# A change to a kernel

A Trainium2 kernel in raw Bass. Each change is traced through the code before it is run; then its result is given, and at the end why.

## The inputs

From the reference program:

~~~python
D_MODEL = 1024
BATCH = 1
SEQ = 256
DEPTH = 2
N_MIXERS = 2
N_RWKV_LAYERS = (DEPTH + 1) // 2
N_GMLP_LAYERS = DEPTH // 2
N_MEM = 256
RWKV_HEAD = 64
RWKV_HEADS = D_MODEL // RWKV_HEAD
LORA_DECAY = 64
LORA_AAA = 64
LORA_GATE = 160
GN_EPS = 64e-5
GMLP_CHUNK = 128
GMLP_WIDTH = 2 * D_MODEL
GMLP_GROUP_DIM = 128
GMLP_GROUPS = GMLP_WIDTH // GMLP_GROUP_DIM
XATTN_HEADS = 4
XATTN_HEAD_DIM = D_MODEL // XATTN_HEADS
D_FF = 2816
RMS_EPS = 1e-6
N_A_LAYERS = DEPTH // 2
N_B_LAYERS = DEPTH - N_A_LAYERS
A_HEADS = 8
A_KEY_DIM = 128
A_VAL_DIM = D_MODEL // A_HEADS
A_FORGET_DIM = A_HEADS * A_KEY_DIM
A_VAL_WIDTH = A_HEADS * A_VAL_DIM
A_IN_WIDTH = 2 * A_FORGET_DIM + 2 * A_VAL_WIDTH
A_CHUNK = 64
B_WINDOWS = (128, 512, 2048)
B_DILATIONS = (1, 4, 16)
B_GROUPS = 3
B_HEADS = 16
B_HEAD_DIM = D_MODEL // B_HEADS
B_QKV_WIDTH = B_GROUPS * B_HEADS * B_HEAD_DIM
B_BLOCK = 128
NUM_BUCKETS = 32
MAX_DISTANCE = 2048
EPS = 1e-6
_drawn_inputs = setup_inputs
def setup_inputs(seed=0):
    out = dict(first_inputs(seed))
    for name, value in second_inputs(seed + 1).items():
        if name != "x":
            out[name + "_2"] = value
    return out
def setup_inputs(seed=0):
    import zlib
    import numpy as np
    out = dict(_drawn_inputs(seed))
    spreads = {}
    factors = {'mem_norm': 4.624,
     'xattn_norm': 7.285,
     'rwkv_w1': 3.633,
     'rwkv_w2': 3.595,
     'rwkv_k_k': 2.846,
     'rwkv_ln_b': 6.795,
     'gmlp_v_norm': 5.664,
     'k_gain_2': 4.108,
     'b_q_gain_2': 3.857}
    for name, (base, spread) in spreads.items():
        noise = np.random.default_rng([zlib.crc32(name.encode()), seed]).standard_normal(out[name].shape)
        drawn = base * np.exp(spread * noise) if base else spread * noise
        out[name] = __import__('jax').numpy.asarray(drawn.astype(out[name].dtype))
    for name, factor in factors.items():
        out[name] = (out[name] * factor).astype(out[name].dtype)
    return out
~~~

## The kernel

This version passes the check below. Parts that the changes do not touch are left out, as marked.

~~~python
from contextlib import ExitStack
import math
import numpy as np
import concourse.bass as bass
from concourse import mybir
F32 = mybir.dt.float32
F32R = mybir.dt.float32r
I32 = mybir.dt.int32
ALU = mybir.AluOpType
ACT = mybir.ActivationFunctionType
AX = mybir.AxisListType
P = 128
T = 256
D = 1024
NC = D // P
F = 2816
FC = F // P
RING = 4
ENTRY_BANKS = (6, 7)
WIDE = FC // 2
EPS = 1e-6
KB = 1024
class Steps:
# ... lines 24 to 29 left out
    def wait(self, eng, label):
        eng.wait_ge(self.sem, self.counts.get(label, 1))
# ... lines 32 to 38 left out
    at, out = 0, {}
# ... lines 40 to 51 left out
COL, N_COLS = pack_columns(VECTORS)
LORA_W, LORA_A, LORA_G = 64, 64, 160
CHUNK = 64
HEAD = 64
GROUPS = 3
WINDOWS, DILATIONS = (128, 512, 2048), (1, 4, 16)
BUCKETS, MAX_DISTANCE = 32, 2048
REACH = 3 * P
NEG = -1e30
def square_masks():
# ... lines 62 to 65 left out
    for lv in range(6):
        b = 1 << lv
        m[f"pair{lv}"] = (r // (2 * b) == c // (2 * b)) & (r % (2 * b) < b) & (c % (2 * b) >= b)
# ... lines 69 to 79 left out
MASKS = ["identity", "ones", "head_ones", "strict", "incl", "causal"] + [f"pair{lv}" for lv in range(7)] + ["pair0_lower", "reset"]
# ... lines 81 to 94 left out
def plan(blocks):
    st = []
    for b in blocks:
        if b.startswith("ffn"):
            st.append(Stage(f"ffn_in{b[3]}", 2 * FC, 1, 8))
            st.append(Stage(f"ffn_out{b[3]}", NC, 2, WIDE))
        elif b == "mem":
            st.append(Stage("mem_kv", 2 * NC, 1, 8))
        elif b == "rwkv":
            st.extend(Stage(f"rwkv_{x}", NC, 1, 8) for x in "rkv")
            if "mem" in blocks:
                st.append(Stage("mem_kv", 2 * NC, 1, 8))
            st.append(Stage("rwkv_o", NC, 1, 8))
        elif b.startswith("xattn"):
            st.extend(Stage(f"{b}_{x}", NC, 1, 8) for x in "qo")
        elif b == "gmlp":
            st.append(Stage("gmlp_uv", 4 * NC, 1, 8))
            st.append(Stage("gmlp_o", NC, 2, 8))
        elif b == "hgrn":
            st.extend(Stage(f"hgrn_{x}", NC, 1, 8) for x in "qfigo")
        elif b == "dil":
            st.extend(Stage(f"dil_{x}{g}", NC, 1, 8) for x in "kqv" for g in range(GROUPS))
            st.append(Stage("dil_o", NC, 1, 8))
    seen, out = set(), []
    for s in st:
        if s.name not in seen:
            seen.add(s.name)
            out.append(s)
    base, row = 0, {8: 0, WIDE: 0}
# ... lines 124 to 127 left out
    for s, nxt in zip(out, out[1:] + [None]):
        s.ahead = nxt.width if nxt else 0
    return out, base, row
BLOCKS = ["ffn0", "rwkv", "mem", "xattn0", "ffn1", "ffn2", "gmlp", "xattn1", "ffn3", "final",
          "ffn4", "hgrn", "ffn5", "ffn6", "dil", "ffn7"]
GAIN_OF = {"ffn0": "ffn1_norm0", "rwkv": "mix_norm0", "xattn0": "xattn_norm0", "ffn1": "ffn2_norm0",
# ... lines 134 to 139 stand in the diff
        assert stage.iters == 2
        body(0, stage.width)
        between()
        body(1, stage.ahead)
        return
    full = stage.iters if stage.ahead == stage.width else stage.iters - 1
    if full > 1:
        with eng.Fori(start, full) as i:
# ... lines 148 to 154 left out
class Resources:
    def __init__(self, nc, ctx, io, counts):
        self.nc, self.io = nc, io
        def sb(name, shape, dt=F32):
            return ctx.enter_context(nc.sbuf_tensor(name, shape, dt))
        def sem(name):
            return ctx.enter_context(nc.semaphore(name))
        self.raw = sb("raw", [P, RING, WIDE * P])
        self.hi = sb("hi", [P, RING, WIDE * P], F32R)
        self.lo = sb("lo", [P, RING, WIDE * P], F32R)
        self.X = sb("X", [P, NC, T])
        self.R = sb("R", [P, T])
        self.STD = sb("STD", [P, T])
        self.SQSUM = sb("SQSUM", [P, T])
        self.SQ = sb("SQ", [P, 2, T])
        self.vec = sb("vec", [P, N_COLS])
        self.cols = sb("cols", [P, ONE_HOT + 15])
        self.masks = sb("masks", [P, len(MASKS), P])
# ... lines 173 to 180 stand in the diff
        self.memv = self.at("memv", 24 * KB, [P, 2, D])
        self.Kh = self.at("Kh", 16 * KB, [P, NC, T], F32R)
        self.Kl = self.at("Kl", 24 * KB, [P, NC, T], F32R)
        self.RKV = self.at("RKV", 84 * KB, [P, T])
        self.gate = self.at("gate", 32 * KB, [P, 2, T])
        self.sgate = self.at("sgate", 34 * KB, [P, 2, T])
# ... lines 187 to 194 stand in the diff
        self.hi_ready = sem("hi_ready")
        self.lo_ready = sem("lo_ready")
        self.slab_used = sem("slab_used")
        self.banks_freed = sem("banks_freed")
        self.h_hi, self.h_lo = sem("h_hi_ready"), sem("h_lo_ready")
# ... lines 200 to 215 left out
        self.out_stored = sem("out_stored")
        self.pe_done = Steps(sem("mixer_products"), counts.setdefault("mixer_products", {}))
        self.act_done = Steps(sem("mixer_activations"), counts.setdefault("mixer_activations", {}))
        self.dve_done = Steps(sem("mixer_vectors"), counts.setdefault("mixer_vectors", {}))
        self.pool_done = Steps(sem("mixer_pool"), counts.setdefault("mixer_pool", {}))
# ... lines 221 to 226 stand in the diff
        i = MASKS.index(name)
        return self.masks[:, i, :] if n == 1 else self.masks[:, i:i + n, :]
    def v1(self, name, c):
        return self.vec[:, COL[name] + c:COL[name] + c + 1]
    def col(self, i):
        return self.cols[:, i:i + 1]
class Shared:
# ... lines 234 to 240 left out
    def act_hi(self, act, s, q, width, turn):
# ... lines 242 to 247 left out
        act.activation(k.hi[:, q, :w], k.raw[:, q, :w], ACT.Copy).then_inc(k.hi_ready, 1)
    def dve_lo(self, dve, s, q, width):
# ... lines 250 to 254 left out
        dve.tensor_tensor(k.lo[:, q, :w], k.raw[:, q, :w], k.hi[:, q, :w].bitcast(F32),
                          ALU.subtract).then_inc(k.lo_ready, 1)
    def sp_stage(self, sp, st):
        k = self.k
        src, w = (k.io["w8"], 8 * P) if st.width == 8 else (k.io["w11"], WIDE * P)
        def body(i, shift):
            for q in range(RING):
# ... lines 262 to 264 left out
                sp.dma_start(k.raw[:, q, :w], src[bass.ds(st.row + shift + RING * i + q, 1), :, :].rearrange(
# ... lines 266 to 289 left out
        for kc in chunks:
# ... lines 291 to 304 left out
    def keys_hi(self, act, c):
        k = self.k
        act.activation(k.Kh[:, c, :], k.X[:, c, :], ACT.Copy, scale=k.v1("kv_norm", c)).then_inc(k.kv_hi, 1)
    def keys_lo(self, dve, c):
        k = self.k
        dve.wait_ge(k.kv_hi, c + 1)
        dve.scalar_tensor_tensor(k.Kl[:, c, :], k.X[:, c, :], k.v1("kv_norm", c), k.Kh[:, c, :].bitcast(F32),
                                 ALU.mult, ALU.subtract).then_inc(k.kv_lo, 1)
    def act_stage(self, act, st, follow=None, between=None, split_first=False):
# ... lines 314 to 322 left out
    def pe_stage(self, pe, st, moving, ready, between=None, after_first=None, rest=False, chunks_first=False, pair=False, entry=False):
# ... lines 324 to 342 left out
        def body(i, skip=0, parted=False):
            for q in range(skip, RING):
                s, kg = st.base + RING * i + q, q % st.per_tile
                pe.wait_ge(k.lo_ready, s + 1)
                if kg == 0:
                    pe.wait_ge(k.banks_freed, s + 1)
                out = k.bank[q - kg][:, :T]
                for kc in range(st.width):
                    if q < st.per_tile:
                        ready(kg, kc)
                    xh, xl = moving(kg, kc)
                    wh, wl = (w[:, q, kc * P:(kc + 1) * P] for w in (k.hi, k.lo))
                    first, last = kg == kc == 0, kg == st.per_tile - 1 and kc == st.width - 1
# ... lines 356 to 386 left out
        elif rest:
            with pe.Fori(1, st.iters) as i:
                body(i)
        elif entry:
# ... lines 391 to 394 left out
            self.norm(pe, "pe")
            self.pe_slab(pe, st.base + 3, k.bank[3], h, chunks=range(NC // 2, NC), first=False, spare=RING)
            for q, b in enumerate(ENTRY_BANKS):
# ... lines 398 to 401 left out
        elif after_first:
            first_pair(after_first)
            if pair:
                return
            body(0, 2, parted=True)
            with pe.Fori(1, st.iters) as i:
                body(i)
        else:
# ... lines 410 to 425 stand in the diff
        if scaled:
            dve.wait_ge(k.rstd_ready, self.norm_n["dve"])
        def body(i, ahead):
            for q in range(RING):
                s = st.base + RING * i + q
# ... lines 431 to 434 left out
                    ins = dve.tensor_tensor(dest(i, q), k.bank[q][:, :T], k.R[:], ALU.mult)
                else:
                    ins = dve.tensor_copy(dest(i, q), k.bank[q][:, :T])
                ins.then_inc(k.banks_freed, 1)
                self.dve_lo(dve, s + RING, q, ahead)
# ... lines 440 to 451 stand in the diff
                eng.activation(k.SQ[:, c % 2, :], src[:, c, :], ACT.Square).then_inc(k.sq_ready, 1)
# ... lines 453 to 460 stand in the diff
                    if self.norm_n["dve"]:
                        eng.wait_ge(k.ss_ready, self.norm_n["dve"])
                    ins = eng.tensor_copy(k.SQSUM[:], k.SQ[:, 0, :])
                else:
                    eng.wait_ge(k.sq_added, nq)
                    ins = eng.tensor_tensor(k.SQSUM[:], k.SQSUM[:], k.SQ[:, c % 2, :], ALU.add)
                ins.then_inc(k.sq_added, 1)
    def prep_all(self, eng, e, src, gain, split=True, square=True, wait=None):
        for c in range(NC):
            self.prep(eng, e, src, gain, c, split, square, wait)
# ... lines 471 to 474 left out
    def act_resid(self, act, st, gain, keys=False):
        k, split = self.k, gain not in UNSPLIT
        for c in range(NC):
            if c == NC - 1 and gain == "mix_norm0":
# ... lines 479 to 482 left out
            if gain:
                self.prep(act, "act", k.X, gain, c, split,
# ... lines 485 to 487 left out
            for kg in range(st.per_tile if st.per_tile > 1 else 0):
                w = st.width if s + kg + RING < st.base + st.slabs else st.ahead
                self.act_hi(act, s + kg + RING, (s + kg) % RING, w, (s + kg) // RING + 1)
        if gain:
            self.prepped("act", split)
            if gain != "mix_norm0":
                act.preload_act_table(ACT.Sqrt)
    def dve_resid(self, dve, st, coef, gain, keys=False):
        k, split = self.k, gain not in UNSPLIT
        late = st.per_tile == 1
        def prepare(c):
            dve.wait_ge(k.banks_freed, RING + st.base + (c + 1) * st.per_tile)
            self.prep(dve, "dve", k.X, gain, c, split)
        for c in range(NC):
# ... lines 502 to 505 left out
            if gain and late and c:
                prepare(c - 1)
            if gain and (c == NC - 1 or not late):
# ... lines 509 to 511 left out
            for kg in range(st.per_tile):
                w = st.width if s + kg + RING < st.base + st.slabs else st.ahead
                self.dve_lo(dve, s + kg + RING, (s + kg) % RING, w)
        if gain:
            self.prepped("dve", split)
    def norm(self, eng, e, then=None):
        k, n = self.k, self.norm_n[e]
        if e == "pe":
            self.square_n["pe"] += NC
            if not n:
                eng.wait_ge(k.norm_constants_loaded, 16 * 2)
            eng.wait_ge(k.sq_added, self.square_n["pe"])
            eng.matmul(k.bank[4][:, :T], k.ones, k.SQSUM[:], start=True, stop=True).then_inc(k.ss_ready, 1)
        elif e == "act":
            eng.wait_ge(k.ss_ready, n + 1)
            if n:
                eng.wait_ge(k.rstd_ready, n)
            eng.activation(k.STD[:], k.bank[4][:, :T], ACT.Sqrt, bias=k.col(C_EPS), scale=1.0 / D).then_inc(k.std_ready, 1)
            if then:
                eng.preload_act_table(then)
        else:
            eng.wait_ge(k.std_ready, n + 1)
            eng.reciprocal(k.R[:], k.STD[:]).then_inc(k.rstd_ready, 1)
        self.norm_n[e] += 1
    def norm_exp(self, eng, e):
        k, n = self.k, self.norm_n[e]
        if e == "act":
            eng.wait_ge(k.ss_ready, n + 1)
            eng.activation(k.STD[:], k.bank[4][:, :T], ACT.Ln, bias=k.col(C_EPS), scale=1.0 / D).then_inc(k.std_ready, 1)
            eng.wait_ge(k.std_ready, n + 1)
            eng.activation(k.R[:], k.STD[:], ACT.Exp, scale=-0.5).then_inc(k.rstd_ready, 1)
        self.norm_n[e] += 1
class FeedForward:
    def __init__(self, sh, name, order, nxt, keys_next=False, keys_now=False):
# ... lines 546 to 562 stand in the diff
        sh.norm(act, "act", ACT.Silu)
        if self.keys_now:
            sh.keys_hi(act, NC - 1)
        def body(i, ahead, split_before=False):
            for j in range(2):
                m, s = 2 * i + j, st.base + RING * i + 2 * j
                g = FC * self.n + m
                turn = st.base // RING + i + 1
                act.wait_ge(k.gate_scaled, g + 1)
                act.wait_ge(k.a_ready, g + 1)
                act.activation(k.sgate[:, j, :], k.gate[:, j, :], ACT.Silu).then_inc(k.silu_done, 1)
                if not (split_before and j == 0):
# ... lines 575 to 581 stand in the diff
            run(act, st, body, start=1)
        else:
            run(act, st, body)
        sh.act_resid(act, self.st_out, self.next_gain, self.keys_next)
    def dve(self, dve):
        sh, k, st = self.sh, self.k, self.st_in
        sh.norm(dve, "dve")
# ... lines 589 to 592 left out
        def body(i, ahead, split_before=False, entry_banks=False):
            for j in range(2):
                m, s = 2 * i + j, st.base + RING * i + 2 * j
                g = FC * self.n + m
# ... lines 597 to 605 left out
                dve.wait_ge(k.silu_done, g + 3)
                dve.wait_ge(k.banks_freed, RING + s + 2)
                dve.wait_ge(k.al_ready, g + 1)
                dve.tensor_tensor(k.act32[:, j, :], k.sgate[:, j, :], k.up[:, j, :], ALU.mult).then_inc(k.a_ready, 1)
                if not (split_before and j == 0):
# ... lines 611 to 618 stand in the diff
            body(1, st.width, entry_banks=True)
            run(dve, st, body, start=2)
        else:
            run(dve, st, body)
        sh.dve_resid(dve, self.st_out, 0.5, self.next_gain, self.keys_next)
class Memory:
    def __init__(self, sh):
        self.sh, self.k, self.st = sh, sh.k, sh.stage["mem_kv"]
        k = sh.k
        self.M = k.at("mem_x", 88 * KB, [P, NC, T])
        self.VT = k.at("mem_vt", k.A0 + 8 * KB, [P, NC, T])
    def pe_half(self, pe, i):
        sh, k, n = self.sh, self.k, self.sh.split_n["pe"]
        s, half = i // 2, i % 2
        sh.pe_slab(pe, self.st.base + s, k.bank[s], lambda kc: (k.Hh[:, kc, :], k.Hl[:, kc, :]),
                   (lambda kc: pe.wait_ge(k.h_lo, n + kc + 1)) if s == 0 else None, chunks=range(4 * half, 4 * half + 4),
                   first=half == 0, whole=half == 1, spare=RING)
    def pe_rest(self, pe):
        sh = self.sh
        sh.split_n["pe"] += NC
        sh.pe_stage_h(pe, self.st, rest=True)
# ... lines 640 to 647 left out
    def load(self, eng, half):
        sl = slice(NC // 2 * half, NC // 2 * (half + 1))
        eng.dma_start(self.M[:, sl, :], self.k.io["mem"][:, sl, :]).then_inc(self.k.mem_loaded[half], 16)
# ... lines 651 to 658 left out
        st = self.st
        self.sh.act_hi(act, st.base + s + RING, s % RING, st.width if s + RING < st.slabs else st.ahead, (st.base + s) // RING + 1)
    def dve_slab(self, dve, s):
        sh, k, st = self.sh, self.k, self.st
        at, q = st.base + s, s % RING
# ... lines 664 to 669 left out
    def act_values(self, act):
        k = self.k
        for b in range(4):
            k.pe_done.wait(act, f"mem.vt{b}")
            src = k.bank[4 + b][:].rearrange("p (c h j) -> p c h j", c=2, h=2)
            dst = k.memv[:, :, 2 * b * P:(2 * b + 2) * P].rearrange("p h (c j) -> p c h j", c=2)
            k.act_done.done(act.activation(dst, src, ACT.Copy), f"mem.v{b}")
class CrossAttention:
    HEADS, DH = 4, 256
    def __init__(self, sh, name, nxt):
        self.sh, self.k, self.name, self.next_gain = sh, sh.k, name, nxt
        self.sq, self.so = sh.stage[f"{name}_q"], sh.stage[f"{name}_o"]
        k = sh.k
        a, n = k.A0, name
# ... lines 684 to 688 left out
        self.st = k.at(n + "st", a + 32 * KB, [P, 4, 4, 2])
    def pe(self, pe):
        sh, k, n = self.sh, self.k, self.name
        sh.pe_first_stage(pe, self.sq)
# ... lines 693 to 731 left out
        sh.pe_stage(pe, self.so, lambda kg, kc: (self.Oh[:, kc, :], self.Ol[:, kc, :]),
                    lambda kg, kc: k.dve_done.wait(pe, f"{n}.ol{kc // 2}"))
    def act(self, act):
        sh, k, n = self.sh, self.k, self.name
        sh.norm(act, "act", ACT.Exp)
        sh.act_stage(act, self.sq)
        def exponentials(h):
# ... lines 739 to 741 left out
            for half in range(2):
                ins = act.activation(self.E[:, h % 2, half, :], k.bank[4 + h % 2][:, half * T:(half + 1) * T], ACT.Exp,
                                     bias=self.st[:, h, 1, half:half + 1], scale=1.0 / 16,
# ... lines 745 to 747 left out
        for h in range(self.HEADS):
# ... lines 749 to 753 left out
            k.act_done.done(act.activation(self.ET[:, h % 2, :], k.bank[6][:], ACT.Copy), f"{n}.et{h}")
            k.pe_done.wait(act, f"{n}.o{h}")
            out = self.Oh[:, 2 * h:2 * h + 2, :].rearrange("p c t -> p (c t)")
            k.act_done.done(act.activation(out, k.bank[7][:], ACT.Copy), f"{n}.oh{h}")
        sh.act_resid(act, self.so, self.next_gain)
    def dve(self, dve):
        sh, k, n = self.sh, self.k, self.name
        sh.norm(dve, "dve")
        sh.dve_project(dve, self.sq, lambda i, q: self.Q[:, bass.ds(RING * i + q, 1), :].rearrange("p a t -> p (a t)"))
        def maximum(h):
            k.pe_done.wait(dve, f"{n}.s{h}")
            src = k.bank[4 + h % 2][:].rearrange("p (b m) -> p b m", b=2)
            k.dve_done.done(dve.tensor_reduce(self.st[:, h, 0, :], src, AX.X, ALU.max), f"{n}.max{h}")
            k.dve_done.wait(dve, f"{n}.max{h}")
            k.dve_done.done(dve.tensor_scalar(self.st[:, h, 1, :], self.st[:, h, 0, :], -1.0 / 16, None, ALU.mult), f"{n}.nmax{h}")
        def low(h):
            k.act_done.wait(dve, f"{n}.oh{h}")
            k.dve_done.done(dve.tensor_tensor(self.Ol[:, 2 * h:2 * h + 2, :].rearrange("p c t -> p (c t)"), k.bank[7][:],
                                              self.Oh[:, 2 * h:2 * h + 2, :].rearrange("p c t -> p (c t)").bitcast(F32),
                                              ALU.subtract), f"{n}.ol{h}")
# ... lines 774 to 787 left out
class GatedMlp:
    G = 16
    def __init__(self, sh, name, nxt):
        self.sh, self.k, self.next_gain = sh, sh.k, nxt
        self.uv, self.so = sh.stage["gmlp_uv"], sh.stage["gmlp_o"]
        k, a = sh.k, sh.k.A0
# ... lines 794 to 807 left out
    def pe(self, pe):
        sh, k, G = self.sh, self.k, self.G
        sh.pe_first_stage(pe, self.uv, pair=True)
        def slab(s):
            sh.pe_slab(pe, self.uv.base + s, k.bank[s % RING], lambda kc: (k.Hh[:, kc, :], k.Hl[:, kc, :]), spare=RING)
# ... lines 813 to 847 left out
        sh.pe_stage(pe, self.so, lambda kg, kc: (self.Gh[:, 8 * kg + kc, :], self.Gl[:, 8 * kg + kc, :]),
                    lambda kg, kc: k.dve_done.wait(pe, f"g.gl{(8 * kg + kc) // 2}"))
    def act(self, act):
        sh, k, st, G = self.sh, self.k, self.uv, self.G
        act.dma_start(self.WS[:], k.io["ws"]).then_inc(k.mixer_loads, 16)
        act.dma_start(self.BS[:], k.io["bs"].partition_broadcast(P)).then_inc(k.mixer_loads, 16)
        sh.norm(act, "act", ACT.Gelu_apprx_tanh)
# ... lines 855 to 865 left out
        def deviation():
            act.preload_act_table(ACT.Sqrt)
            k.pe_done.wait(act, "g.ss")
            k.act_done.done(act.activation(k.STD[:], k.bank[4][:, :T], ACT.Sqrt, bias=k.col(C_EPS), scale=1.0 / (2 * D)), "g.std")
            act.preload_act_table(ACT.Gelu_apprx_tanh)
        def turned(b):
            k.pe_done.wait(act, f"g.vt{b}")
            out = self.VT[:, 4 * b:4 * b + 4, :].rearrange("p a d -> p (a d)")
            k.act_done.done(act.activation(out, k.bank[5 + b % 2][:], ACT.Copy), f"g.vt{b}")
        def product(b):
            k.dve_done.wait(act, f"g.usv{b}")
            k.act_done.done(act.activation(self.Gh[:, 2 * b:2 * b + 2, :], self.U[:, 2 * b:2 * b + 2, :], ACT.Copy), f"g.gh{b}")
# ... lines 878 to 881 left out
        for u in range(G):
# ... lines 883 to 888 left out
            for b in self.PRODUCTS.get(u - 1, ()):
                product(b)
        for u in range(G - 1, G + 1):
            for b in self.PRODUCTS.get(u, ()):
# ... lines 893 to 895 left out
    def dve(self, dve):
        sh, k, st, G = self.sh, self.k, self.uv, self.G
        sh.norm(dve, "dve")
# ... lines 899 to 912 left out
        def scale(g):
            v = self.V[:, g, :]
            k.dve_done.done(dve.scalar_tensor_tensor(v, v, k.v1("v_norm", g), self.RV[:], ALU.mult, ALU.mult), f"g.vn{g}")
# ... lines 916 to 928 left out
        def low(b):
            k.act_done.wait(dve, f"g.gh{b}")
            k.dve_done.done(dve.tensor_tensor(self.Gl[:, 2 * b:2 * b + 2, :], self.U[:, 2 * b:2 * b + 2, :],
                                              self.Gh[:, 2 * b:2 * b + 2, :].bitcast(F32), ALU.subtract), f"g.gl{b}")
# ... lines 933 to 940 left out
        for u in range(G):
# ... lines 942 to 946 left out
            if 0 <= u - 2 < 8:
                scale(2 * (u - 2))
                scale(2 * (u - 2) + 1)
            if 0 <= u - 6 < 8:
                mixed(u - 6)
            for b in self.PRODUCTS.get(u, ()):
                product(b)
            for b in self.PRODUCTS.get(u - 1, ()):
# ... lines 955 to 957 left out
class FinalNorm:
    def __init__(self, sh, name, nxt):
        self.sh, self.k, self.next_gain = sh, sh.k, nxt
    def pe(self, pe):
        self.sh.norm(pe, "pe")
        self.sh.pe_keep_awake(pe, 13, self.k.ones)
    def act(self, act):
        k = self.k
        self.sh.norm(act, "act")
        self.sh.prep_all(act, "act", k.X, self.next_gain, wait=lambda c: act.wait_ge(k.x_scaled, c + 1))
    def dve(self, dve):
        k = self.k
        self.sh.norm(dve, "dve")
        dve.wait_ge(k.rstd_ready, self.sh.norm_n["dve"])
        for c in range(NC):
            dve.scalar_tensor_tensor(k.X[:, c, :], k.X[:, c, :], k.v1("final_norm", c), k.R[:],
# ... lines 974 to 976 left out
class Hgrn2:
    H = 8
    def __init__(self, sh, name, nxt):
        self.sh, self.k, self.next_gain = sh, sh.k, nxt
        k, a = sh.k, sh.k.A0
        def big(n, offset, dt=F32):
            return k.at("h" + n, offset, [P, NC, T], dt)
        self.Q, self.CUM, self.K, self.V, self.G = (big(n, a + 8 * KB * j) for j, n in enumerate(("Q", "CUM", "K", "V", "G")))
# ... lines 985 to 987 left out
        self.S = k.at("hS", 24 * KB, [P, 2 * self.H, P])
        self.SX = k.at("hSX", 32 * KB, [P, self.H, P])
# ... lines 990 to 992 left out
        self.scaled = [n for n, s in enumerate(self.STEPS) if s != "diagonal"]
# ... lines 994 to 997 left out
    def subtract(self, eng, done, n):
        k, s, a, i = self.k, self.STEPS[n], self.level(n), self.scaled.index(n)
        if i >= 3:
            before = self.scaled[i - 3]
            k.pe_done.wait(eng, f"h.gram{before}.{self.quarters(before) - 1}")
# ... lines 1003 to 1010 left out
        done.done(eng.tensor_tensor(out, cum, ref, ALU.subtract), f"h.d{n}")
    def gram_bank(self, n, b):
        return self.k.bank[b + 4 * (n % 2 if n else 1)]
    def pe(self, pe):
        sh, k, H = self.sh, self.k, self.H
        sh.pe_first_stage(pe, sh.stage["hgrn_q"])
        for x in "fi":
            sh.pe_stage_h(pe, sh.stage[f"hgrn_{x}"])
# ... lines 1019 to 1055 left out
        for j in range(NC):
            sh.pe_slab(pe, g + j, k.bank[j % RING], lambda kc: (k.Hh[:, kc, :], k.Hl[:, kc, :]), spare=RING)
# ... lines 1058 to 1070 left out
        for b in range(4):
            bank = k.bank[4 + b]
            k.dve_done.wait(pe, f"h.take{last}.{b}")
            for j in range(2):
                h = 2 * b + j
                v0, v1 = self.VT[:, 0, h * P:(h + 1) * P], self.VT[:, 1, h * P:(h + 1) * P]
# ... lines 1077 to 1079 left out
                ins = pe.matmul(o1, v1, self.S[:, 2 * h + 1, :], start=False, stop=True)
# ... lines 1081 to 1084 left out
        sh.pe_stage(pe, sh.stage["hgrn_o"], lambda kg, kc: (self.Oh[:, kc, :], self.Ol[:, kc, :]),
                    lambda kg, kc: k.dve_done.wait(pe, f"h.ol{kc // 2}"), chunks_first=True)
    def act(self, act):
        sh, k, H = self.sh, self.k, self.H
        d = lambda ins, label: k.act_done.done(ins, label)
        sh.norm(act, "act", ACT.Exp)
        C = self.C
        k.dve_done.wait(act, "h.lbd")
        d(act.activation(C[:, 2:4, :], C[:, 0:2, :], ACT.Exp), "h.lbe")
        st = sh.stage["hgrn_q"]
        def silu(i, q):
            act.wait_ge(k.banks_freed, RING + st.base + RING * i + q + 1)
            a = self.Q[:, bass.ds(RING * i + q, 1), :].rearrange("p a t -> p (a t)")
            act.activation(a, a, ACT.Silu).then_inc(k.proj_act, 1)
        def decays(n):
            s, a = self.STEPS[n], self.level(n)
            k.dve_done.wait(act, f"h.d{n}")
            if s == "cross":
                right, left, src = a[:, :, P:], a[:, :, :P], self.CUM[:, :, P:]
            else:
                v = a[:].rearrange("p c (n b) -> p (c n) b", b=2 << s)
                right, left, src = v[:, :, 1 << s:], v[:, :, :1 << s], v[:, :, 1 << s:]
            d(act.activation(right, src, ACT.Exp), f"h.er{n}")
            if s != 0:
                d(act.activation(left, left, ACT.Exp, scale=-1.0), f"h.el{n}")
        def log_decay(h):
            s = self.LV[1][:, h, :]
            d(act.activation(s, s, ACT.Ln, bias=C[:, 6, h:h + 1], scale=C[:, 7, h:h + 1]), f"h.lnf{h}")
        def scale_key(h):
            s = self.K[:, h, :]
            d(act.activation(s, s, ACT.Copy, scale=C[:, 7, h:h + 1]), f"h.k{h}")
# ... lines 1116 to 1118 left out
        sh.act_stage(act, st, silu, split_first=True)
# ... lines 1120 to 1122 left out
        for j in range(NC):
            split("i", j)
            if j == 0:
                d(act.activation(self.K[:], self.CUM[:], ACT.Sigmoid, scale=-1.0), "h.nsig")
# ... lines 1127 to 1135 left out
        for j in range(NC):
            split("g", j)
            if j == 1:
                for b in range(4):
                    k.pe_done.wait(act, f"h.vt{b}")
                    dst = self.VT[:, :, 2 * b * P:(2 * b + 2) * P].rearrange("p h (c j) -> p c h j", c=2)
                    d(act.activation(dst, k.bank[4 + b][:].rearrange("p (c h j) -> p c h j", c=2, h=2), ACT.Copy), f"h.vt{b}")
# ... lines 1143 to 1149 left out
        for t in range(6):
# ... lines 1151 to 1154 left out
            if 1 <= t < 5:
# ... lines 1156 to 1158 left out
                d(act.activation(r, k.bank[4 + b][:].rearrange("p (h t) -> p h t", h=2), ACT.Ln, bias=k.col(C_EPS), scale=1.0 / P),
                  f"h.oln{b}")
                k.act_done.wait(act, f"h.oln{b}")
                d(act.activation(r, r, ACT.Exp, scale=-0.5), f"h.ors{b}")
            if t >= 2:
                b = t - 2
                k.dve_done.wait(act, f"h.o32{b}")
                d(act.activation(self.Oh[:, 2 * b:2 * b + 2, :], self.Y[:, 2 * b:2 * b + 2, :], ACT.Copy), f"h.oh{b}")
        sh.act_resid(act, sh.stage["hgrn_o"], self.next_gain)
    def dve(self, dve):
        sh, k, H, C = self.sh, self.k, self.H, self.C
# ... lines 1170 to 1172 left out
        sh.norm(dve, "dve")
        l0, l1 = (k.vec[:, COL[n]:COL[n] + NC] for n in ("lb0", "lb1"))
        d(dve.tensor_tensor(C[:, 4, :], l0, l1, ALU.max), "h.lbm")
        d(dve.tensor_tensor(C[:, 0, :], l0, C[:, 4, :], ALU.subtract), "h.lb0")
        d(dve.tensor_tensor(C[:, 1, :], l1, C[:, 4, :], ALU.subtract), "h.lbd")
# ... lines 1178 to 1183 left out
        def project(x, dst):
            sh.dve_project(dve, sh.stage[f"hgrn_{x}"],
                           lambda i, q: dst[:, bass.ds(RING * i + q, 1), :].rearrange("p a t -> p (a t)"))
# ... lines 1187 to 1200 left out
        def take(n, quarters=range(4)):
            s = self.STEPS[n]
            for b in quarters:
# ... lines 1204 to 1207 left out
                else:
                    out, m = self.S[:, 4 * b:4 * b + 4, :], bcast(k.mask("identity" if s == "diagonal" else f"pair{s}"), 4)
# ... lines 1210 to 1230 left out
        for j in range(NC):
# ... lines 1232 to 1237 left out
            if j == 6:
                k.dve_done.wait(dve, f"h.cum{H - 1}.1")
                self.subtract(dve, k.dve_done, 0)
        for j in range(NC):
            slab("g", self.G, j)
            if j == 0:
                dve.wait_ge(k.proj_act, NC)
                k.act_done.wait(dve, f"h.k{H - 1}")
                multiply(0)
            if j == 1:
                self.subtract(dve, k.dve_done, 1)
# ... lines 1249 to 1254 left out
            if j == 6:
                self.subtract(dve, k.dve_done, 2)
        last = len(self.STEPS) - 1
        for n in range(2, last - 1):
            multiply(n)
            self.subtract(dve, k.dve_done, self.scaled[self.scaled.index(n) + 1])
# ... lines 1261 to 1264 left out
        for t in range(7):
            if t < 4:
# ... lines 1267 to 1270 left out
                k.dve_done.done(dve.scalar_tensor_tensor(self.Y[:, sl, :], k.bank[4 + t][:].rearrange("p (h t) -> p h t", h=2),
                                                         k.v1("a_out_gain", 0), self.G[:, sl, :], ALU.mult, ALU.mult), f"h.yg{t}")
# ... lines 1273 to 1278 left out
            if t >= 3:
# ... lines 1280 to 1282 left out
                k.dve_done.done(dve.tensor_tensor(self.Ol[:, sl, :], self.Y[:, sl, :], self.Oh[:, sl, :].bitcast(F32), ALU.subtract),
                                f"h.ol{b}")
        sh.dve_resid(dve, sh.stage["hgrn_o"], 1.0, self.next_gain)
class Dilated:
    FIRST, ORDER = (tuple((x, g) for x in order for g in range(GROUPS)) for order in ("kqv", "qkv"))
    def __init__(self, sh, name, nxt):
        self.sh, self.k, self.next_gain = sh, sh.k, nxt
        k, a = sh.k, sh.k.A0
# ... lines 1291 to 1300 left out
        self.S = k.at("dS", a + 27 * KB, [P, 2, 9, P])
        self.st = k.at("dst", a + 37 * KB, [P, 4, 2, 2])
# ... lines 1303 to 1312 left out
        self.bias = nc.dram_tensor("dil_bias", (48, REACH), F32).ap()
        self.loads = 32 + k.loads_before
        k.loads_before += 32
    def order(self, c):
        return self.ORDER if c else self.FIRST
    def slab(self, c, x, g):
        return self.base + 9 * c + self.order(c).index((x, g))
# ... lines 1320 to 1334 left out
    def sp(self, sp):
        sh, k = self.sh, self.k
        for c in range(NC):
            for x, g in self.order(c):
# ... lines 1339 to 1341 left out
    def pe(self, pe):
        sh, k = self.sh, self.k
        n = sh.split_n["pe"]
        sh.split_n["pe"] += NC
        for c in range(NC):
            for i, (x, g) in enumerate(self.order(c)):
                s = self.slab(c, x, g)
                if x == "q":
                    sh.pe_slab(pe, s, self.bank(s), lambda kc: (k.Hh[:, kc, :], k.Hl[:, kc, :]),
                               (lambda kc: pe.wait_ge(k.h_lo, n + kc + 1)) if c == g == 0 else None)
# ... lines 1352 to 1357 left out
                if c == 0 and i == 1:
                    sh.norm(pe, "pe")
# ... lines 1360 to 1381 left out
        sh.pe_slab(pe, s, k.bank[0], moving, ready, chunks=early, whole=False)
# ... lines 1383 to 1387 left out
        sh.pe_slab(pe, s, k.bank[0], moving, ready, chunks=late, first=False, whole=False)
# ... lines 1389 to 1409 left out
    def pe_values(self, pe, c):
# ... lines 1411 to 1415 left out
        first, rest = (k.bank[b] for b in self.value_banks(c))
        for half in range(2):
            for g in range(GROUPS):
                j = GROUPS * half + g
                out = first[:, j * P:(j + 1) * P] if j < 4 else rest[:, (j - 4) * P:(j - 3) * P]
# ... lines 1421 to 1450 left out
    def pe_transposes(self, pe, c, half):
# ... lines 1452 to 1456 left out
        for n, (b, j) in enumerate(places):
# ... lines 1458 to 1473 left out
    def act(self, act):
        sh, k = self.sh, self.k
# ... lines 1476 to 1478 left out
        for c in range(NC):
            for i, (x, g) in enumerate(self.order(c)):
                s = self.slab(c, x, g)
                sh.act_hi(act, s + RING, s % RING, 8, s // RING + 1)
                if c == 0 and i == 1:
                    k.pe_done.wait(act, "d.bias")
                    d(act.activation(self.BR[:], k.bank[7][:48, :REACH], ACT.Copy), "d.bias")
                    k.act_done.wait(act, "d.bias")
                    act.dma_start(self.bias, self.BR[:]).then_inc(k.mixer_stores, 16)
                    sh.norm(act, "act")
                    act.preload_act_table_set("natural_log_exp_and_others")
                    act.wait_ge(k.rstd_ready, sh.norm_n["act"])
                    d(act.activation(self.RR[:], k.R[:, ::-1], ACT.Copy), "d.rr")
# ... lines 1492 to 1525 left out
    def act_load(self, act, c):
# ... lines 1527 to 1529 left out
        for e in range(2):
            src = bass.AP(self.bias.tensor, (2 * c + e) * REACH, [[1, P], [16 * REACH, GROUPS], [1, T]])
            act.dma_start(self.B[c % 2][:, e], src).then_inc(k.pair_loaded[c % 2], 16)
# ... lines 1533 to 1538 left out
    def act_key_scales(self, act, c):
# ... lines 1540 to 1542 left out
        k.act_done.done(act.activation(self.RK[:, :2, :].rearrange("p g t -> p (g t)"), k.bank[5][:], ACT.Ln, bias=eps,
                                       scale=1.0 / HEAD), f"d.lk{c}")
        k.act_done.done(act.activation(self.RK[:, 2, :], k.bank[6][:, :T], ACT.Ln, bias=eps, scale=1.0 / HEAD), f"d.lk{c}")
        k.act_done.wait(act, f"d.lk{c}")
        k.act_done.done(act.activation(self.RK[:], self.RK[:], ACT.Exp, scale=-0.5), f"d.rk{c}")
    def act_query_scales(self, act, c):
# ... lines 1549 to 1551 left out
        k.act_done.done(act.activation(r, k.bank[7][:, :12], ACT.Ln, bias=k.col(C_EPS), scale=1.0 / HEAD), f"d.lq{c}")
        k.act_done.wait(act, f"d.lq{c}")
        k.act_done.done(act.activation(r, r, ACT.Exp, scale=-0.5), f"d.rq{c}")
    def act_values(self, act, c):
        k = self.k
        k.pe_done.wait(act, f"d.vt{c}")
        first, rest = (k.bank[b] for b in self.value_banks(c))
        flat = self.VT[:].rearrange("p h g f -> p (h g f)")
        k.act_done.done(act.activation(flat[:, :512], first[:], ACT.Copy), f"d.vt{c}")
        k.act_done.done(act.activation(flat[:, 512:], rest[:, :T], ACT.Copy), f"d.vt{c}")
# ... lines 1562 to 1568 left out
    def act_probabilities(self, act, c, half):
        k, at = self.k, self.block(half, 0, 0)
        k.pe_done.wait(act, f"d.t{c}.{half}")
        for b, n in self.turned_banks(c, half):
            k.act_done.done(act.activation(self.PT[:, at:at + n, :], k.bank[b][:, :n * P].rearrange("p (a t) -> p a t", a=n),
                                           ACT.Copy), f"d.pt{c}.{half}")
# ... lines 1575 to 1579 left out
    def act_heads(self, act, c):
        k = self.k
        k.pe_done.wait(act, f"d.o{c}.0")
        k.act_done.done(act.activation(self.out(self.Oh, c), self.turned(), ACT.Copy), f"d.oh{c}")
    def dve(self, dve):
        sh, k = self.sh, self.k
        d = lambda ins, label: k.dve_done.done(ins, label)
        kg, qg = (k.vec[:, COL[n]:COL[n] + GROUPS] for n in ("k_gain", "q_gain"))
# ... lines 1588 to 1667 left out
class Rwkv7:
# ... lines 1669 to 1674 left out
        self.sh, self.k, self.next_gain = sh, sh.k, nxt
        k = sh.k
        self.st = {x: sh.stage[f"rwkv_{x}"] for x in "rkvo"}
        def big(n, kb, dt=F32):
            return k.at("r" + n, kb * KB, [P, NC, T], dt)
        self.H, self.DX = big("H", 0), big("DX", 8)
# ... lines 1681 to 1684 left out
        self.R, self.K, self.V, self.SIG, self.A, self.G = (big(n, kb) for n, kb in
            (("R", 72), ("K", 80), ("V", 48), ("SIG", 88), ("A", 96), ("G", 56)))
# ... lines 1687 to 1725 left out
    def sp(self, sp):
        k = self.k
        for dst, src in ((self.W1[:], k.io["lora_w1"]), (self.A1[:], k.io["lora_a1"]), (self.LOWER[:], k.io["lower"]),
                         (self.G1[:, :, :P], k.io["lora_g1"][:, :, :P])):
            sp.dma_start(dst, src).then_inc(k.mixer_loads, 16)
# ... lines 1731 to 1733 left out
    def pe(self, pe):
        sh, k, st = self.sh, self.k, self.st
# ... lines 1736 to 1738 left out
        def project(x, between=None):
            hi, lo = self.split[x]
            sh.pe_stage(pe, st[x], lambda kg, kc: (hi[:, kc, :], lo[:, kc, :]),
                        lambda kg, kc: k.dve_done.wait(pe, f"r.rlo{kc}" if x == "r" else f"r.{x}lo"), between,
# ... lines 1743 to 1758 left out
        for pair in range(4):
# ... lines 1760 to 1772 left out
        for j in range(2):
            for pair in range(4):
                if not j:
                    k.act_done.wait(pe, f"r.l2{4 + pair}")
# ... lines 1777 to 1796 left out
        sh.pe_stage(pe, st["o"], lambda kg, kc: (self.Oh[:, kc, :], self.Ol[:, kc, :]),
                    lambda kg, kc: k.dve_done.wait(pe, f"r.ol{kc}"))
# ... lines 1799 to 1822 left out
        k, sh, base = self.k, self.sh, self.st["v"].base
# ... lines 1824 to 1847 left out
        k, sh, c = self.k, self.sh, NC - 1
# ... lines 1849 to 2004 left out
    def pe_after(self, pe, c):
        k, z, AR = self.k, c % 2, self.ar(c)
        AX, VT, BKT, LN, MQ = self.AX[z], self.VT[z], self.BKT[z], self.LN[z], self.MQ[z]
# ... lines 2008 to 2099 left out
    def act(self, act):
        sh, k, st = self.sh, self.k, self.st
        d = lambda ins, label: k.act_done.done(ins, label)
        load = lambda dst, src: act.dma_start(dst, src).then_inc(k.mixer_loads, 16)
# ... lines 2104 to 2107 left out
        for pair in range(4):
# ... lines 2109 to 2126 left out
        for n in range(12):
            kind, pair = ("wa"[n % 2], n // 2) if n < 8 else ("g", n - 8)
# ... lines 2129 to 2189 left out
    def act_round(self, act, n):
# ... lines 2191 to 2193 left out
        after, before, pre, post = 0 <= a < NC, 0 <= b < NC, p < NC, 0 <= o < NC
# ... lines 2195 to 2257 left out
        if before:
            k.pe_done.wait(act, f"r.t2{b}")
            src = k.bank[6][:].rearrange("p (k h f) -> p h k f", k=2, h=2)
# ... lines 2261 to 2266 left out
        sh, k, st = self.sh, self.k, self.st
# ... lines 2268 to 2498 left out
        sh, k, st = self.sh, self.k, self.st
# ... lines 2500 to 2564 left out
def make_blocks(sh, blocks):
    out, n_ffn = [], 0
    flow = [b for b in blocks if b != "mem"]
    for n, b in enumerate(flow):
        nxt = flow[n + 1] if n + 1 < len(flow) else None
        gain = "final_norm" if nxt == "final" else GAIN_OF.get(nxt)
# ... lines 2571 to 2580 left out
        sh = Shared(k, blocks)
# ... lines 2582 to 2584 left out
        sh.memory = memory
# ... lines 2586 to 2670 left out
def lay_out(a, blocks):
# ... lines 2672 to 2707 left out
    ffn = [(a["ffn1_w_in"][0], a["ffn1_w_out"][0]), (a["ffn2_w_in"][0], a["ffn2_w_out"][0]),
# ... lines 2709 to 2712 left out
    for st in plan(blocks)[0]:
# ... lines 2714 to 2737 left out
def kernel(**inputs):
# ... lines 2739 to 2742 left out
    for _ in range(2):
        nc = bacc.Bacc("TRN2", target_bir_lowering=False, num_devices=1)
        io = {n: nc.dram_tensor(f"in_{n}", x.shape, F32, kind="ExternalInput").ap() for n, x in arrays.items()}
        io["out"] = nc.dram_tensor("out_x", (P, NC, T), F32, kind="ExternalOutput").ap()
# ... lines 2747 to 2749 left out
~~~

## The check

Each version is built for the chip and then run in the instruction-level simulator with its race detector on. The run must end, and the outputs must be finite and agree with the reference within bounds. A version can fail by a data race, a semaphore race, a deadlock, NaN or inf, wrong values, a read of memory that it has not written, or a refusal by the build. The simulator fills memory that was never written with NaN and refuses most reads of bytes that still belong to an earlier tile.

## Change 1, to the kernel above

~~~diff
--- before.py
+++ after.py
@@ -134,6 +134,8 @@
            "ffn2": "ffn1_norm1", "gmlp": "mix_norm1", "xattn1": "xattn_norm1", "ffn3": "ffn2_norm1",
            "ffn4": "norm_gain00", "hgrn": "norm_gain01", "ffn5": "norm_gain02",
            "ffn6": "norm_gain10", "dil": "norm_gain11", "ffn7": "norm_gain12"}
+PHASE_H = ((32, 32), (96, 96), (64, 0), (0, 64), (32, 96), (0, 32), (96, 32), (64, 32))
+PHASE_A = ((64, 96), (0, 96), (32, 0), (64, 64), (32, 64), (96, 0), (96, 64), (0, 0))
 UNSPLIT = ("final_norm", "mix_norm0")
 def run(eng, stage, body, between=None, start=0):
     if between:
@@ -173,8 +175,8 @@
         self.sel = sb("sel", [P, NC * 16])
         self.base = -(-nc.sbuf_base // 64) * 64
         self.room = nc.sbuf_usable_end - self.base
-        self.arena = sb("arena", [P, (self.room - 128) // 4])
-        self.limit = self.room - 128
+        self.arena = sb("arena", [P, (self.room - 64) // 4])
+        self.limit = self.room
         self.Hh = self.at("Hh", 0, [P, NC, T], F32R)
         self.Hl = self.at("Hl", 8 * KB, [P, NC, T], F32R)
         self.memk = self.at("memk", 16 * KB, [P, NC, T])
@@ -187,8 +189,13 @@
         self.up = self.at("up", 36 * KB, [P, 2, T])
         self.act32 = self.at("act32", 38 * KB, [P, 2, T])
         self.A0 = 40 * KB
-        self.Ah = self.at("Ah", self.A0, [P, FC, T], F32R)
-        self.Al = self.at("Al", self.A0 + 22 * KB, [P, FC, T], F32R)
+        self.H = {None: (self.Hh, self.Hl)}
+        self.A = []
+        for n, (h, a) in enumerate(zip(PHASE_H, PHASE_A)):
+            self.H[GAIN_OF[f"ffn{n}"]] = tuple(self.at(f"H{x}{n}", 8 * KB * j + h[j], [P, NC, T], F32R)
+                                               for j, x in enumerate("hl"))
+            self.A.append(tuple(self.at(f"A{x}{n}", self.A0 + 22 * KB * j + a[j], [P, FC, T], F32R)
+                                for j, x in enumerate("hl")))
         self.bank = [ctx.enter_context(nc.psum_tensor(f"bank{b}", [P, 512], F32)) for b in range(8)]
         self.ident, self.ones, self.head_ones = self.mask("identity"), self.mask("ones"), self.mask("head_ones")
         self.landed = [sem(f"slab_landed{q}") for q in range(RING)]
@@ -221,6 +228,7 @@
         self.loads_before = 0
     def at(self, name, offset, shape, dt=F32):
         size = 4 * int(np.prod(shape[1:]))
+        offset += P * ((offset >= 16 * KB) + (offset >= 84 * KB))
         assert offset + size <= self.limit, (name, offset, size, self.limit)
         return self.nc.alloc_sbuf_tensor_at(name, shape, dt, offset=self.base + offset)
     def mask(self, name, n=1):
@@ -410,16 +418,17 @@
             body(0, parted=True)
             with pe.Fori(1, st.iters) as i:
                 body(i)
-    def pe_first_stage(self, pe, st, pair=False):
+    def pe_first_stage(self, pe, st, pair=False, gain=None):
         self.split_n["pe"] += NC
-        self.pe_stage_h(pe, st, lambda: self.norm(pe, "pe"), pair=pair)
-    def pe_entry_stage(self, pe, st):
+        self.pe_stage_h(pe, st, lambda: self.norm(pe, "pe"), pair=pair, gain=gain)
+    def pe_entry_stage(self, pe, st, gain):
         k = self.k
         self.split_n["pe"] += NC
-        self.pe_stage_h(pe, st, entry=True)
-    def pe_stage_h(self, pe, st, after_first=None, rest=False, pair=False, entry=False):
+        self.pe_stage_h(pe, st, entry=True, gain=gain)
+    def pe_stage_h(self, pe, st, after_first=None, rest=False, pair=False, entry=False, gain=None):
         k, n = self.k, self.split_n["pe"] - NC
-        self.pe_stage(pe, st, lambda kg, kc: (k.Hh[:, kc, :], k.Hl[:, kc, :]),
+        Hh, Hl = k.H[gain]
+        self.pe_stage(pe, st, lambda kg, kc: (Hh[:, kc, :], Hl[:, kc, :]),
                       lambda kg, kc: pe.wait_ge(k.h_lo, n + kc + 1), after_first=after_first, rest=rest, pair=pair, entry=entry)
     def dve_project(self, dve, st, dest, scaled=True, before=None, between=None):
         k = self.k
@@ -440,12 +449,13 @@
         run(dve, st, body, between)
     def prep(self, eng, e, src, gain, c, split=True, square=True, wait=None):
         k = self.k
+        Hh, Hl = k.H.get(gain, k.H[None])
         ns, nq = self.split_n[e] + c, self.square_n[e] + c
         if e == "act":
             if wait:
                 wait(c)
             if split:
-                eng.activation(k.Hh[:, c, :], src[:, c, :], ACT.Copy, scale=k.v1(gain, c)).then_inc(k.h_hi, 1)
+                eng.activation(Hh[:, c, :], src[:, c, :], ACT.Copy, scale=k.v1(gain, c)).then_inc(k.h_hi, 1)
             if square:
                 if nq >= 2:
                     eng.wait_ge(k.sq_added, nq - 1)
@@ -453,8 +463,8 @@
         else:
             if split:
                 eng.wait_ge(k.h_hi, ns + 1)
-                eng.scalar_tensor_tensor(k.Hl[:, c, :], src[:, c, :], k.v1(gain, c),
-                                         k.Hh[:, c, :].bitcast(F32), ALU.mult, ALU.subtract).then_inc(k.h_lo, 1)
+                eng.scalar_tensor_tensor(Hl[:, c, :], src[:, c, :], k.v1(gain, c),
+                                         Hh[:, c, :].bitcast(F32), ALU.mult, ALU.subtract).then_inc(k.h_lo, 1)
             if square:
                 eng.wait_ge(k.sq_ready, nq + 1)
                 if c == 0:
@@ -546,17 +556,19 @@
         self.sh, self.k, self.n, self.next_gain = sh, sh.k, order, nxt
         self.keys_next, self.keys_now = keys_next, keys_now
         self.st_in, self.st_out = sh.stage[f"ffn_in{name[3]}"], sh.stage[f"ffn_out{name[3]}"]
+        self.gain = GAIN_OF[name]
+        self.Ah, self.Al = self.k.A[order]
     def pe(self, pe):
         sh, k = self.sh, self.k
         if self.n == 0:
             pe.wait_ge(k.x_loaded[0], 16)
             sh.pe_keep_awake(pe, 5, k.X[:, 0, :P], k.X[:, 1, :])
-            sh.pe_entry_stage(pe, self.st_in)
+            sh.pe_entry_stage(pe, self.st_in, self.gain)
         else:
-            sh.pe_first_stage(pe, self.st_in)
+            sh.pe_first_stage(pe, self.st_in, gain=self.gain)
         done = 2 + FC * self.n
         sh.pe_stage(pe, self.st_out,
-                    lambda kg, kc: (k.Ah[:, kg * WIDE + kc, :], k.Al[:, kg * WIDE + kc, :]),
+                    lambda kg, kc: (self.Ah[:, kg * WIDE + kc, :], self.Al[:, kg * WIDE + kc, :]),
                     lambda kg, kc: pe.wait_ge(k.al_ready, done + WIDE * kg + kc + 1))
     def act(self, act):
         sh, k, st = self.sh, self.k, self.st_in
@@ -575,7 +587,7 @@
                     sh.act_hi(act, s + RING, 2 * j, ahead, turn)
                     sh.act_hi(act, s + 1 + RING, 2 * j + 1, ahead, turn)
                 act.wait_ge(k.a_ready, g + 3)
-                act.activation(k.Ah[:, bass.ds(m, 1), :].rearrange("p a t -> p (a t)"), k.act32[:, j, :],
+                act.activation(self.Ah[:, bass.ds(m, 1), :].rearrange("p a t -> p (a t)"), k.act32[:, j, :],
                                ACT.Copy).then_inc(k.ah_ready, 1)
         if self.n == 0:
             body(0, st.width, split_before=True)
@@ -611,8 +623,8 @@
                     sh.dve_lo(dve, s + 1 + RING, 2 * j + 1, ahead)
                 dve.wait_ge(k.ah_ready, g + 1)
                 dve.wait_ge(k.a_ready, g + 3)
-                dve.tensor_tensor(k.Al[:, bass.ds(m, 1), :].rearrange("p a t -> p (a t)"), k.act32[:, j, :],
-                                  k.Ah[:, bass.ds(m, 1), :].rearrange("p a t -> p (a t)").bitcast(F32),
+                dve.tensor_tensor(self.Al[:, bass.ds(m, 1), :].rearrange("p a t -> p (a t)"), k.act32[:, j, :],
+                                  self.Ah[:, bass.ds(m, 1), :].rearrange("p a t -> p (a t)").bitcast(F32),
                                   ALU.subtract).then_inc(k.al_ready, 1)
         if self.n == 0:
             body(0, st.width, split_before=True)
~~~

### Trace

1. The diff, hunk by hunk.
 - `PHASE_H`, `PHASE_A`: eight (hi, lo) byte offsets each, one pair per feed-forward.
 - `arena` grows by 64 bytes and `limit` rises by 128 bytes.
 - `self.Ah`/`self.Al` give way to `self.H` (keyed by gain) and `self.A` (by order), placed at `8 * KB * j + h[j]` and `A0 + 22 * KB * j + a[j]`.
 - `at` adds 128 bytes from 16 KiB up and 128 more from 84 KiB up.
 - `pe_first_stage`, `pe_entry_stage`, `pe_stage_h`: a `gain` selects the pair that PE reads.
 - `prep`: ACT writes and DVE writes go to `k.H.get(gain, k.H[None])`.
 - `FeedForward`: `self.gain`, `self.Ah`, `self.Al`; the PE, ACT and DVE lines use them. No semaphore or bank changes.

2. Space. The growth is 256 bytes at the top, against 128 more bytes of `limit`. `self.room` depends on `N_COLS` and `nc.sbuf_base`, which the printed lines do not give, so the total cannot be formed. The printed high offset, Rwkv7's "A" at 96 KiB, ends at 104 KiB + 256. Nothing here closes against the limit or for it.

3. Does the shift in `at` keep neighbours apart at the 16 KiB border? `Hl` copies start at 8 KiB + h[1] and end at 16 KiB + h[1], at most 16 KiB + 96. The next region, `memk` and `Kh`, now starts at 16 KiB + 128. Separate.

4. The same at 40 KiB. `act32` ends at 38 KiB + 128 + 2 KiB = 40 KiB + 128. `Ah` copies start at 40 KiB + 128 + a[0], with a[0] >= 0. Separate. At 84 KiB, `Al` ends at 62 KiB + 128 + a[1] + 22 KiB, at most 84 KiB + 224. `RKV` starts at 84 KiB + 256. Separate.

5. Names. The writer for ffn n is the previous block's `act_resid`/`dve_resid`, which passes `gain`; `GAIN_OF["ffn2"]` is `"ffn1_norm1"`. PE uses `self.gain = GAIN_OF[name]`, the same key. `order` indexes `k.A` and the `zip` enumerates the same numbers 0 to 7. For attention and mixer blocks `pe_first_stage` passes no gain and gets `k.H[None]`; `prep` finds "xattn_norm0" or "mix_norm1" absent from the dict and also takes `k.H[None]`. Names agree. The entry stage's `h` in `pe_stage` is defined in lines left out, so it stays open.

6. Is the hi tensor separate from its own lo tensor? The size of `[P, NC, T]` is 8 * 256 * 4 = 8192 bytes, exactly 8 KiB. So hi covers [h0, 8192 + h0) and lo begins at 8192 + h1. They are disjoint only if h0 <= h1.
 - n=0 (32,32), n=1 (96,96): disjoint.
 - n=2 (64,0): hi ends at 8256, lo begins at 8192. 64 bytes are shared.
 - n=3 (0,64), n=4 (32,96), n=5 (0,32): disjoint.
 - n=6 (96,32): 64 bytes shared. n=7 (64,32): 32 bytes shared.
 The `at` shift does not help, since both offsets are below 16 KiB.

7. Which elements? For n=2 the last 64 bytes of hi are `Hh[:, 7, 240:256]`. The first 64 bytes of lo are `Hl[:, 0, 0:16]`. They are the same bytes of every partition.

8. The accumulation of A, likewise: `[P, FC, T]` is 22 * 1024 = 22528 bytes = 22 KiB. n=2 (32,0): 32 bytes shared, `Ah[:, 21, 248:256]` with `Al[:, 0, 0:8]`. n=5 (96,0): 96 bytes. n=6 (96,64): 32 bytes. The others, (64,96), (0,96), (64,64), (32,64), (0,0), are disjoint.

9. Could the order of accesses make the sharing harmless for ffn2's H? It is written during ffn1's output stage, 16 slabs, per_tile 2.
 - c=0: ACT writes `Hh[0]`, increments `h_hi`; DVE waits on it, writes `Hl[0]`, increments `h_lo`.
 - Middle, c=3: `Hh[3]` and `Hl[3]` touch no shared byte.
 - c=7: ACT writes `Hh[7]`, which includes the 64 bytes holding `Hl[0]` for tokens 0 to 15. The low parts of chunk 0 are then lost.

10. The reader. PE in ffn2's first stage waits for `pe.wait_ge(k.h_lo, n + kc + 1)`; at kc=0 that is n + 1, which DVE's chunk 0 meets long before chunk 7. At kc=0 of the first slab its other waits are `lo_ready >= s + 1` and `banks_freed >= s + 1`. With s the base of the stage, the `dve_lo` for s is issued by `dve_resid` with `s + kg + RING`, at c=6 (slabs 12 and 13 load 16 and 17), also before chunk 7. `banks_freed` for slab s concerns the bank's use four slabs back. None of these waits names ACT's chunk 7.

11. Does something order ACT's write after PE's read instead? The printed ACT write `eng.activation(Hh[:, c, :], ...)` has in front of it only the residual's waits for X (lines left out) and, through c=6's square, `sq_added >= nq - 1`. X chunk 7 follows PE's ffn1 slab 15, the last one before ffn2's first read. PE goes straight from slab 15 to `Hl[0]`, while DVE adds the residual of chunk 7 and ACT writes `Hh[7]`. No printed increment of PE's ffn2 slab is awaited by that path; waiting for it would also be circular, since PE needs `h_lo` of chunk 7 to finish that slab. So PE's read of `Hl[:, 0, 0:16]` and ACT's write of `Hh[:, 7, 240:256]` are unordered.

12. The Trainium skill (The Big Picture) says that the engines have independent instruction streams and synchronize only through semaphores. So this pair is a race in SBUF on every schedule, whichever side wins in time.

13. ACT's write against DVE's earlier write of `Hl[0]`: `sq_added` from chunk 0's add follows the `Hl[0]` write on the DVE queue, so this pair is probably ordered. The race does not depend on it.

14. The A overlap in ffn2: PE's output stage waits for `al_ready >= done + WIDE * kg + kc + 1`. `Al[0]` has been damaged when ACT writes m=21, and PE's first slab may read it beside that write. It is met later than the H fault.

15. Values. Losing low parts, or replacing them by full-size high parts, would give wrong numbers at tokens 0 to 15, since `Hl[0]` would hold values of the size of h. This shows at the output, after the race detector's report in ffn2's entry. Space and the unseen `h` remain minor risks. The forecast is a data race between ACT's chunk 7 and PE's first read in ffn2.

Verdict before the run: it fails with a data race (chance of passing: 4 in 100).

### Result

The version failed with a data race.

~~~text
RaceCondition: Single-core race (core 0)
WRITE(Hh2_68) without proper synchronization with prior op READ(Hl2_69) which is PE instruction #6433, but this WRITE is only synchronized with PE instructions through #6410.
Prior Instruction I-15886 :  PE Matmult out=[dt.float32@bank1_set:[[512, 128], [1, 256]]] in=[dt.float32r@Hl2_69_set:[[2048, 128], [1, 256]], dt.float32r@hi_set+1408:[[5632, 128], [1, 128]]] start_tensor_calc=False stop_tensor_calc=False tile_size=(128, 128) tile_position=(0, 0) 
Current Instruction I-3449 : ACT Activation wait:S[banks_freed]>=188 out=[dt.float32r@Hh2_68_set+1792:[[2048, 128], [1, 256]]] in=[dt.float32@X_set+1792:[[2048, 128], [1, 256]], 0, dt.float32@vec_set+63:[[279, 128], [1, 1]], 0] func=ActivationFunctionType.Copy  update:S[h_hi_ready]++1
Prior Instruction Traceback:
  File
~~~

## Trying a fix

Steps 6 and 7 found it: `WRITE(Hh2_68)` at +1792 is chunk 7, `READ(Hl2_69)` is chunk 0 in PE #6433, ordered only through #6410. Every (hi, lo) pair needs hi <= lo, so `PHASE_H` 2, 6, 7 and step 8's `PHASE_A` 2, 5, 6 change.

~~~diff
--- before.py
+++ after.py
@@ -135,6 +135,6 @@
            "ffn4": "norm_gain00", "hgrn": "norm_gain01", "ffn5": "norm_gain02",
            "ffn6": "norm_gain10", "dil": "norm_gain11", "ffn7": "norm_gain12"}
-PHASE_H = ((32, 32), (96, 96), (64, 0), (0, 64), (32, 96), (0, 32), (96, 32), (64, 32))
-PHASE_A = ((64, 96), (0, 96), (32, 0), (64, 64), (32, 64), (96, 0), (96, 64), (0, 0))
+PHASE_H = ((32, 32), (96, 96), (64, 64), (0, 64), (32, 96), (0, 32), (64, 96), (32, 64))
+PHASE_A = ((64, 96), (0, 96), (32, 32), (64, 64), (32, 64), (96, 96), (0, 64), (0, 0))
 UNSPLIT = ("final_norm", "mix_norm0")
 def run(eng, stage, body, between=None, start=0):
~~~

All sixteen pairs now have hi <= lo, so no hi tensor reaches its lo tensor, and the eight pairs of each table stay distinct. No offset exceeds 96, so `Hl` still ends before 16 KiB + 128 and `Al` before 84 KiB + 256; the space total is unchanged. What remains is the unprinted `h` of the entry stage and aliasing in left-out mixer tensors, either of which the first fault may have hidden. Chance of passing: 87 in 100.

The patched version passed the check.

The run confirms that these sixteen pairs, all with hi <= lo, pass the whole check, so the unprinted `h` and the left-out aliasing raised no fault; the patched version was not run on a chip. The patch cures the overlap by placement, with no added waits. It gives up six of the sixteen chosen offset pairs. No run made the three `PHASE_H` edits alone, so a failure from the `PHASE_A` overlaps is not proven.

## Why change 1 failed

The lo region starts exactly one hi size after the hi region, so hi is clear of lo only if the first offset is at most the second. The rule comes from the arithmetic of the offsets in the code. Before the change both regions had no offset and met exactly.

A chip can compute wrong values here too: the Trainium skill (The Big Picture) calls unsynchronized access to the same memory a real hazard.

The trace in hindsight. The forecast of a race in ffn2 was right. Steps 6 and 7 decided it, and steps 10 and 11 gave the missing order.

Step 5 is false where it makes `act_resid`/`dve_resid` the writer for every ffn n: before ffn4 the block is `FinalNorm`, whose ACT part writes through `prep_all` with `self.next_gain`, and ffn0 has no previous block. For ffn4 the keys still agree, the writer for ffn0 stands in lines left out, and ffn2 is written as the step says.

Step 13 is false in "chunk 0's add": at `c == 0` DVE issues `tensor_copy(k.SQSUM[:], k.SQ[:, 0, :])`; the adds begin at chunk 1.

The reported read goes into bank1, the second slab. Step 15's "PE's first read" is not the printed pair, though the same bytes are read.

Step 11 leans on left-out residual waits. The printed `banks_freed>=188` settles them: `plan` puts ffn_out1 at 168 with 16 slabs, and 4 + 168 + 16 is the freeing of ffn1's last output slab. The step's "only" is false: the `act_hi` calls of the earlier chunks in `act_resid` also stand before the write, with waits in lines left out. The message shows that no wait before the write orders it after PE beyond #6410.

The open `h` of step 5 and the space of step 2 did not fail, neither before the race nor in the patched version. The race that step 14 expects from the A overlap is not shown by any run.

To carry over. When a change gives adjacent hand-placed buffers separate small offsets, and the first exactly fills the gap, check each pair for a first offset larger than the second; then ask which engine still reads the shared bytes when the last chunk is written.
